# A change to a kernel

A Trainium2 kernel in raw Bass. Each change is traced through the code before it is run; then its result is given, and at the end why.

## The inputs

From the reference program:

~~~python
D_MODEL = 1024
BATCH = 1
SEQ = 256
DEPTH = 1
D_MIX = 512
N_BRANCH = 3
GLA_HEADS = 4
GLA_DK = 64
GLA_DV = 128
GLA_RANK = 16
GLA_TAU = 16.0
GLA_CHUNK = 64
POOL_WINDOWS = (2, 4, 8, 16)
POOL_GROUPS = 4
POOL_GC = D_MIX // POOL_GROUPS
MOBA_HEADS = 8
MOBA_DH = D_MIX // MOBA_HEADS
MOBA_BLOCK = 256
MOBA_TOPK = 3
MOBA_QBLOCK = 128
D_FF = -(-8 * D_MODEL // (3 * 256)) * 256
EPS = 1e-6
NEG = -1e30
IN_SIZES = (GLA_HEADS * GLA_DK, GLA_HEADS * GLA_DK, GLA_HEADS * GLA_DV, GLA_RANK,
            GLA_HEADS * GLA_DV, D_MIX, D_MIX, D_MIX, D_MIX, N_BRANCH * D_MODEL)
D_IN = sum(IN_SIZES)
CHUNK = 64
NEG_BIG = -1e30
HG_HEADS = 8
HG_DK = 128
HG_DV = 128
HG_QK = HG_HEADS * HG_DK
HG_W = HG_HEADS * HG_DV
ML_HEADS = 4
ML_DQK = 128
ML_DV = 256
ML_CONV = 4
ML_QK = ML_HEADS * ML_DQK
ML_W = ML_HEADS * ML_DV
MB_HEADS = 16
MB_P = 64
MB_GROUPS = 4
MB_N = 128
MB_CONV = 4
MB_W = MB_HEADS * MB_P
MB_CONV_DIM = MB_W + 2 * MB_GROUPS * MB_N
D_FF_2 = 2816
FFN_CONV = 3
def setup_inputs(seed=0):
    out = dict(first_inputs(seed))
    for name, value in second_inputs(seed + 1).items():
        if name != "x":
            out[name + "_2"] = value
    return out
def setup_inputs(seed=0):
    import zlib
    import numpy as np
    out = dict(_drawn_inputs(seed))
    spreads = {}
    factors = {'hg_norm_g_2': 7.161,
     'ml_conv_b_2': 8.0,
     'ml_norm_g_2': 7.109,
     'mb_conv_b_2': 6.664,
     'mb_d_2': 4.949,
     'mb_norm_g_2': 3.735,
     'ffn_conv_b_2': 6.475,
     'norm2_g_2': 5.228}
    for name, (base, spread) in spreads.items():
        noise = np.random.default_rng([zlib.crc32(name.encode()), seed]).standard_normal(out[name].shape)
        drawn = base * np.exp(spread * noise) if base else spread * noise
        out[name] = jnp.asarray(drawn.astype(out[name].dtype))
    for name, factor in factors.items():
        out[name] = (out[name] * factor).astype(out[name].dtype)
    return out
~~~

## The kernel

This version passes the check below. Parts that the changes do not touch are left out, as marked.

~~~python
import concourse.bass as bass
from concourse import mybir
from contextlib import ExitStack
import numpy as np
F32 = mybir.dt.float32
F32R = mybir.dt.float32r
I32 = mybir.dt.int32
ACT = mybir.ActivationFunctionType
ALU = mybir.AluOpType
AX = mybir.AxisListType
T = 256
D = 1024
KT = D // 128
FF = 2816
FT = FF // 128
PW = 2048
EPS = 1e-6
NEG = -1e30
RING = 3
LEVELS = [128, 64, 32, 16, 8, 4, 2, 1]
# ... lines 21 to 33 left out
PAIRS1 = (
# ... lines 35 to 43 left out
    + [("T", "none", j, 0) for j in range(4)]
# ... lines 45 to 48 left out
PAIRS2 = (
    [("B", "copy", at + 2 * j, 1.0) for half in ((0, 1), (2, 3)) for at in (HFG, HQ) for j in half]
    + [("A", "copyA", at + j, 4) if at == HI else ("B", "copy", at + 2 * j, 1.0)
       for half in ((0, 1), (2, 3)) for at in (HI, HG) for j in half]
# ... lines 53 to 62 left out
    + [("T", "none", j, 0) for j in range(4)]
)
N1, N2, NF = len(PAIRS1), len(PAIRS2), FT + FT // 2
FFN1 = N1
BLK2 = N1 + NF
FFN2 = BLK2 + N2
NPAIRS = FFN2 + NF
# ... lines 70 to 78 left out
def taken(p):
    who = {"copy": "act_taken", "tanh": "act_taken", "copyA": "act_taken", "copyV": "act_taken", "none": None}.get(PAIR[p][1], "dve_taken")
    act = ("copy", "tanh", "copyA", "copyV")
    return who, sum((PAIR[x][1] in act) == (who == "act_taken") for x in PAIR if x <= p and PAIR[x][1] != "none")
COLS = {}
_n = 0
for _name, _k in (("norm_mix_pre", KT), ("norm_ffn_pre", KT),
                  ("gla_b_g", 2), ("gla_norm", 1), ("pool_scale", 4), ("norm1_g", KT), ("hg_norm", 1),
                  ("ml_norm", 2), ("mb_d", KT), ("mb_norm", KT), ("norm2_g", KT),
# ... lines 88 to 96 left out
def constants():
# ... lines 98 to 102 left out
    for n, half in enumerate(LEVELS[3:]):
        same = (f // (2 * half)) == (e // (2 * half))
        c[:, CLEVEL + (n + 1) * 32:CLEVEL + (n + 2) * 32] = same & (f % (2 * half) < half) & (e % (2 * half) >= half)
# ... lines 106 to 111 left out
    for n in range(20):
        row, half = (n, 64 + n) if n < 16 else (32 + n - 16, 96 + n - 16)
        c[[row, half], CSEL + n] = 1.0
    return c
def causal_mask():
    s, t = np.arange(128)[:, None], np.arange(128)[None, :]
    return np.where(s <= t, 0.0, NEG).astype(np.float32)
def build(nc, *arrays):
    with ExitStack() as ctx:
        program(nc, ctx, *arrays)
def program(nc, ctx, stream, xt, cols, consts, masks, g1w, g2w, poolw, rows_w, rows, gains, out):
    def sb(name, shape, dt=F32):
        return ctx.enter_context(nc.sbuf_tensor(name, shape, dt))
    sems = {}
    def S(name):
        if name not in sems:
            sems[name] = ctx.enter_context(nc.semaphore(name))
        return sems[name]
    raw = sb("raw", [128, RING, PW])
    whi = sb("whi", [128, RING, PW], F32R)
# ... lines 132 to 139 stand in the diff
    P = sb("P", [128, POOL_TILES, T])
    C = sb("C", [128, NCONST])
    CR = sb("CR", [128, 276], F32R)
    PC = sb("PC", [128, NCOLS])
    G1W = sb("G1W", [128, KT * 16])
    RW = sb("RW", [68, 8])
    SC = sb("SC", [128, 128])
    R = sb("R", [36, 7 * T])
    RF = sb("RF", [128, 384], F32R)
    SM = R[0:16, 0:3 * T]
# ... lines 150 to 157 stand in the diff
    ident = C[:, CIDENT:CIDENT + 128]
    def col(name, i=0):
        return PC[:, COLS[name] + i:COLS[name] + i + 1]
    CHUNKS = [(0, 0), (0, 1), (1, 0), (1, 1)]
    def scaled(h, c):
        return P[:, OUT + 4 * h + 2 * c:OUT + 4 * h + 2 * c + 2, :].rearrange("p a t -> p (a t)")
    def chunk(h, c):
        return X[:, h, c * 512:c * 512 + 512]
    block = ctx.enter_context(nc.Block())
    @block.sync
    def _(sp):
        def load(p, slot):
            src = stream[p] if isinstance(p, int) else stream[bass.ds(p, 1), :, :].rearrange("a p n -> p (a n)")
            sp.dma_start(raw[:, slot, :], src).then_inc(arrived[slot], 16)
        for h in range(2):
            sp.dma_start(X[:, h, :], xt[:, h, :]).then_inc(S(f"x_loaded{h}"), 16)
# ... lines 174 to 195 left out
    def bank(n):
        return pm[:, n * 512:(n + 1) * 512]
    def split_hi(act, p, slot, turn):
        act.wait_ge(arrived[slot], turn * 16 + 16)
        if not isinstance(p, int) or p >= RING:
            act.wait_ge(pair_done, p - (RING - 1))
        act.activation(whi[:, slot, :], raw[:, slot, :], ACT.Copy).then_inc(hi_ready, 1)
    def split_lo(dve, p, slot):
        dve.wait_ge(hi_ready, p + 1)
        if not isinstance(p, int) or p >= RING:
            dve.wait_ge(pair_done, p - (RING - 1))
        dve.tensor_tensor(wlo[:, slot, :], raw[:, slot, :], whi[:, slot, :].bitcast(F32), ALU.subtract).then_inc(lo_ready, 1)
    def first_hi(act):
        act.wait_ge(S("first_arrived"), 16)
        act.activation(whi[:, 0, 0:PW // 2], raw[:, 0, 0:PW // 2], ACT.Copy).then_inc(S("first_hi_ready"), 1)
        act.wait_ge(arrived[0], 16)
        act.activation(whi[:, 0, PW // 2:], raw[:, 0, PW // 2:], ACT.Copy).then_inc(hi_ready, 1)
    def first_lo(dve):
        for ready, done, at in ((S("first_hi_ready"), S("first_lo_ready"), slice(0, PW // 2)), (hi_ready, lo_ready, slice(PW // 2, PW))):
            dve.wait_ge(ready, 1)
            dve.tensor_tensor(wlo[:, 0, at], raw[:, 0, at], whi[:, 0, at].bitcast(F32), ALU.subtract).then_inc(done, 1)
    def three_passes(pe, dst, lhs, rhs, first, last, **kw):
# ... lines 218 to 224 stand in the diff
                    pe.wait_ge(S(need), 4 * rewrite + k // 2 + 1)
                if rewrite == 0 and need == "x_hi" and k % 4 == 0:
                    pe.wait_ge(lo_ready if k else S("first_lo_ready"), 1)
# ... lines 228 to 235 stand in the diff
        if rewrite != 0:
            pe.wait_ge(lo_ready, p + 1)
        if rewrite is not None:
            first_pair(pe, slot, rewrite)
            return
        w = [t[:, slot, :] for t in (whi, wlo)]
        if form == "BR1":
            q = p - (FFN1 - 10)
            for g in range(4):
                br = (4 * q + g) % 3
                dst = (pp[slot][:, g * 256:g * 256 + 256] if g < 2
                       else bank(slot)[:, (g - 2) * 256:(g - 2) * 256 + 256])
                for k in range(4):
                    y = [Y[:, 8 * part + br * 4 + k if br < 2 else 16 + 8 * part + k, :] for part in range(2)]
                    at = (g * 4 + k) * 128
                    done = three_passes(pe, dst, [u[:, at:at + 128] for u in w], y, k == 0, k == 3)
            done.then_inc(pair_done, 1)
            return
        x = [XH, XL]
# ... lines 255 to 257 left out
        for half in range(2):
            for k in range(KT):
                dst = pp[slot][:, half * 256:half * 256 + 256]
                if form == "A":
                    lhs = [u[:, k, half * 128:half * 128 + 128] for u in x]
                    rhs = [u[:, k * 256:k * 256 + 256] for u in w]
                else:
                    at = k * 256 + half * 128
                    lhs = [u[:, at:at + 128] for u in w]
                    rhs = ([u[:, k, :] for u in x] if x else [Y[:, base + 8 * part + k, :] for part in range(2)])
                done = three_passes(pe, dst, lhs, rhs, k == 0, k == KT - 1)
        done.then_inc(pair_done, 1)
    def out_pair(pe, p, slot, n, rewrite):
# ... lines 271 to 275 left out
        for kq in range(4):
            for h in range(2):
                if h == 0 and kq % 2 == 0:
                    pe.wait_ge(S("x_hi"), 4 * rewrite + kq // 2 + 1)
                    pe.wait_ge(S("x_lo"), 4 * rewrite + kq // 2 + 1)
                done = token_passes(pe, acc(h, n), slot, kq, h, kq * 512, kq == 0, False)
        done.then_inc(pair_done, 1)
    def out_end(pe, p, rewrite):
        for h in range(2):
            for c in range(2):
                pe.wait_ge(lo_ready, p + c + 1)
                for kq in range(4):
                    k = 4 + kq
                    if h == 0 and c == 0 and kq % 2 == 0:
                        pe.wait_ge(S("x_hi"), 4 * rewrite + k // 2 + 1)
                        pe.wait_ge(S("x_lo"), 4 * rewrite + k // 2 + 1)
                    done = token_passes(pe, acc(h, c), (p + c) % RING, k, h, kq * 512, False, kq == 3)
                done.then_inc(pair_done if h else S("acc_done"), 1)
    def token_passes(pe, dst, slot, k, h, at, first, last):
        t = slice(h * 128, h * 128 + 128)
        pe.matmul(dst, XH[:, k, t], whi[:, slot, at:at + 512], start=first, stop=False, skip_group_check=True)
        pe.matmul(dst, XH[:, k, t], wlo[:, slot, at:at + 512], start=False, stop=False, skip_group_check=True)
        return pe.matmul(dst, XL[:, k, t], whi[:, slot, at:at + 512], start=False, stop=last, skip_group_check=True)
    def evac_act(act, p, spec):
        form, kind, at, arg = spec
        ps = pp[p % RING]
        if kind in ("copy", "tanh", "copyA", "copyV", "conv"):
            act.wait_ge(pair_done, p + 1)
        if kind == "copy":
            act.activation(P[:, at:at + 2, :], ps[:, :].rearrange("p (a t) -> p a t", a=2), ACT.Copy,
                           scale=arg).then_inc(S("act_taken"), 1)
        elif kind == "tanh":
            act.activation(P[:, at:at + 2, :], ps[:, :].rearrange("p (a t) -> p a t", a=2), ACT.Tanh,
                           scale=arg).then_inc(S("act_taken"), 1)
        elif kind == "copyA":
            act.activation(P[:, at:at + arg + 1:arg, :], ps[:, :].rearrange("p (a t) -> p a t", a=2),
                           ACT.Copy).then_inc(S("act_taken"), 1)
        elif kind == "copyV":
            act.activation(mlstm_values()[:, arg::4, 0:256], ps[:, :].rearrange("p (a t) -> p a t", a=2), ACT.Copy).then_inc(S("act_taken"), 1)
        elif kind == "conv":
            for h in range(2):
                act.activation(P[:, at + h, :], ps[:, h * 256:h * 256 + 256], ACT.Identity,
                               bias=col("conv_b", arg + h), scale=col("conv_w", 72 + arg + h)).then_inc(conv_started, 1)
    dve_count = {"conv": 0}
    def evac_dve(dve, p, spec):
        form, kind, at, arg = spec
        ps = pp[p % RING]
        own = (S("dve_taken"), taken(p)[1])
        if kind == "conv":
# ... lines 325 to 327 left out
            for k in (2, 1, 0):
                lag = 3 - k
                for h in range(2):
                    if before[h]:
                        settled(dve, before[h])
                    i = dve.scalar_tensor_tensor(P[:, at + h, lag:], ps[:, h * 256:h * 256 + 256 - lag],
                                                 col("conv_w", 24 * k + arg + h), P[:, at + h, lag:],
                                                 ALU.mult, ALU.add)
# ... lines 336 to 341 left out
        elif kind == "mix2":
            dve.wait_ge(pair_done, p + 1)
            g = GATE2[arg] + 2 * at
            flat = ps[:, :].rearrange("p (a t) -> p a t", a=2)
            dst = HF[:, 2 * at:2 * at + 2, :] if arg == 0 else P[:, g:g + 2, :]
            dve.scalar_tensor_tensor(dst, P[:, g:g + 2, :], 1.0, flat, ALU.add, ALU.mult).then_inc(S("dve_taken"), 1)
            if arg:
                dve.wait_ge(*own)
                i = dve.tensor_tensor(HF[:, 2 * at:2 * at + 2, :], HF[:, 2 * at:2 * at + 2, :], P[:, g:g + 2, :], ALU.add)
# ... lines 351 to 354 left out
        elif kind == "mix1":
            dve.wait_ge(pair_done, p + 1)
            groups = [divmod(4 * at + g, 3) for g in range(4)]
            for g, (m, br) in enumerate(groups):
                src = (ps[:, g * 256:g * 256 + 256] if g < 2
                       else bank(p % RING)[:, (g - 2) * 256:(g - 2) * 256 + 256])
                gt = GATE1 + 8 * br + m
                i = dve.scalar_tensor_tensor(P[:, gt, :] if br else HF[:, m, :], P[:, gt, :], 1.0, src, ALU.add, ALU.mult)
# ... lines 363 to 367 left out
            for g, (m, br) in enumerate(groups):
                if g == 3:
                    dve.wait_ge(*own)
                if br:
                    i = dve.tensor_tensor(HF[:, m, :], HF[:, m, :], P[:, GATE1 + 8 * br + m, :], ALU.add)
# ... lines 373 to 376 left out
    def wait_evac(eng, p, of=("act_taken", "dve_taken")):
# ... lines 378 to 382 left out
        for who, n in found.items():
            if who in of:
                eng.wait_ge(S(who), n)
    chains = {}
    def mark(eng, ins):
        name = "chain_" + chains["names"][id(eng)]
# ... lines 389 to 391 left out
    def settled(eng, n):
        eng.wait_ge(S("chain_" + chains["names"][id(eng)]), n)
    def link(eng, ins):
        settled(eng, mark(eng, ins))
    class Stream:
        def __init__(self, eng, who):
            self.eng, self.who, self.p = eng, who, 0
            chains.setdefault("names", {})[id(eng)] = who
        def start(self):
            for p in range(2):
                if self.who == "act":
                    split_hi(self.eng, p, p, 0)
                elif self.who == "dve":
                    split_lo(self.eng, p, p)
        def ahead(self, p):
            if p + 2 < NPAIRS:
                if self.who == "act":
                    split_hi(self.eng, p + 2, (p + 2) % RING, (p + 2) // RING)
                elif self.who == "dve":
                    split_lo(self.eng, p + 2, (p + 2) % RING)
        def evac(self, p):
            if p in PAIR:
                if self.who == "act":
                    evac_act(self.eng, p, PAIR[p])
                elif self.who == "dve":
                    evac_dve(self.eng, p, PAIR[p])
        def go(self, n=1):
            for _ in range(n):
# ... lines 420 to 422 left out
                if self.who == "pe" and PAIR[p][0] == "T":
                    if PAIR[p][2] < 2:
                        out_pair(self.eng, p, p % RING, PAIR[p][2], self.rewrite)
                    elif PAIR[p][2] == 2:
                        out_end(self.eng, p, self.rewrite)
                elif self.who == "pe":
                    if p - RING in PAIR:
                        who, n = taken(p - RING)
                        self.eng.wait_ge(S(who), n)
                    pair_matmuls(self.eng, p, p % RING, PAIR[p][0], self.rewrite)
                    self.rewrite = None
# ... lines 434 to 438 left out
        def window(self, first, n, rewrite=None):
            assert self.p == first, (self.p, first)
            self.first, self.stop, self.rewrite = first, first + n, rewrite
# ... lines 442 to 447 left out
    def wait_acc(eng, use, n):
        last = (FFN1, BLK2, FFN2, NPAIRS)[use]
        if use in (0, 2) and n >= 2:
            eng.wait_ge(pair_done, last - 1 if n == 2 else last)
        elif n == 3:
            eng.wait_ge(pair_done, last)
        else:
            eng.wait_ge(S("acc_done"), (0, 2, 5, 7)[use] + n + 1)
    def stat(n, i):
        at = 88 + 10 * (n % 3) + i
        return SC[:, at:at + 1]
    POST_NORMS, PRE_NORMS = (1, 3), (0, 2, 4, 5, 6)
    squares = []
    def of_norm(what, n, count):
        kind, turn = ("post", POST_NORMS.index(n)) if n in POST_NORMS else ("pre", PRE_NORMS.index(n))
        return S(f"{kind}_{what}"), (4 if what == "partial" else 2) * turn + count
    def square(act, n, h, c, use=None, loaded=False, updated=None):
        if use is not None:
# ... lines 466 to 472 left out
        at = SQ + 2 * (len(squares) % 2)
        act.activation(P[:, at:at + 2, :].rearrange("p a t -> p (a t)"), acc(h, c) if use is not None else chunk(h, c),
# ... lines 475 to 502 left out
    def norm_bias(dve, n, h):
        dve.wait_ge(*of_norm("partial", n, 2 * h + 1))
        dve.tensor_scalar(stat(n, 4 + h), stat(n, 2 * h), 1.0 / D, EPS, ALU.mult, ALU.add).then_inc(of_norm("bias", n, 0)[0], 1)
# ... lines 506 to 512 left out
    def post_add(dve, n, h, gained, chunks=(0, 1)):
        for c in chunks:
            settled(dve, gained[c])
            dve.scalar_tensor_tensor(chunk(h, c), scaled(h, c), stat(n, 8 + h), chunk(h, c), ALU.mult, ALU.add)\
# ... lines 517 to 545 left out
    def add_dve(dve, use, h, c):
        wait_acc(dve, use, 2 * h + c)
        dve.tensor_tensor(chunk(h, c), chunk(h, c), acc(h, c), ALU.add).then_inc(S("x_updated"), 1)
# ... lines 549 to 562 left out
    def last_scale_act(act, h, c):
        act.wait_ge(S("last_gained"), 2 * h + c + 1)
        act.wait_ge(S("last_scales"), h + 1)
        act.activation(scaled(h, c), scaled(h, c), ACT.Copy, scale=stat(6, 8 + h)).then_inc(S(f"result_ready{h}{c}"), 1)
    def scale_of(h):
        return P[:, 44, h * 128:h * 128 + 128]
    def turn_lo(dve, n, r, gain):
        for k in range(0, KT, 2):
            dve.wait_ge(S("x_hi"), 4 * rewrites[n] + k // 2 + 1)
            for j in range(k, k + 2):
                i = dve.scalar_tensor_tensor(XL[:, j, :], turned(r, j), col(gain, j), XH[:, j, :].bitcast(F32), ALU.mult, ALU.subtract)
            i.then_inc(S("x_lo"), 1)
    def gate_words(part, n):
        return Y[:, 3 * part:3 * part + 3, :].rearrange("p a t -> p (a t)")[:, 0:n]
    def gate_hi(act, raw_w, n):
        act.activation(gate_words(0, n), raw_w, ACT.Copy).then_inc(S("gate_w_hi"), 1)
    def gate_lo(dve, raw_w, n, use):
        dve.wait_ge(S("gate_w_hi"), use)
        dve.tensor_tensor(gate_words(1, n), raw_w, gate_words(0, n).bitcast(F32), ALU.subtract).then_inc(S("gate_w_lo"), 1)
    def gate_rows(pe, dst, m, use):
        pe.wait_ge(S("gate_w_lo"), use)
        for k in range(KT):
# ... lines 585 to 594 stand in the diff
            pe.matmul((bank(0) if to is None else to)[:, 0:width], tile[:, 0:128], tile[:, 0:width], start=True, stop=True)
    IDLE_PASSES = {0: (RF, 384, 18), 2: (CR, 256, 27)}
    def turn_pe(pe, r):
        if r == 0:
            pe.wait_ge(S("scalars_set"), 5)
        elif r == 1:
            pe.wait_ge(S("masks_rounded"), 1)
        if r in IDLE_PASSES:
# ... lines 603 to 609 stand in the diff
                if h == 1 and j % 2:
                    i.then_inc(S("x_turned"), 1)
    def turn_act(act, n, r, gain):
        for j in range(KT):
            if j % 2 == 0:
                act.wait_ge(S("x_turned"), 4 * r + j // 2 + 1)
            i = act.activation(XH[:, j, :], turned(r, j), ACT.Identity, scale=col(gain, j))
            if j % 2:
                i.then_inc(S("x_hi"), 1)
    def load_sqrt(act):
        link(act, act.activation(SC[:, 123:124], SC[:, 125:126], ACT.Sqrt))
    rewrites = {0: 0, 2: 2, 4: 3, 5: 5}
    mixes = {1: 1, 2: 4}
    def lo_part(dve, base, k, scale=1.0):
        dve.wait_ge(S("x_hi"), base + k // 2 + 1)
        dve.scalar_tensor_tensor(XL[:, k:k + 2, :], HF[:, k:k + 2, :], scale, XH[:, k:k + 2, :].bitcast(F32),
                                 ALU.mult, ALU.subtract).then_inc(S("x_lo"), 1)
    def mix_act(act, b, k):
        act.wait_ge(S(f"mixed_ready{b}"), k + 2 if b == 1 else k // 2 + 1)
        act.activation(XH[:, k:k + 2, :], HF[:, k:k + 2, :], ACT.Copy, scale=0.5).then_inc(S("x_hi"), 1)
    eps1, eps4, one, eps16 = (SC[:, 127:128], SC[:, 126:127], SC[:, 125:126], SC[:, 124:125])
    def words(tile, start, n):
        return P[:, :, :].rearrange("p a t -> p (a t)")[:, tile * T + start:tile * T + start + n]
# ... lines 633 to 646 left out
    def blocks(ap, half):
        return ap.rearrange("p a t -> p (a t)").rearrange("p (n w) -> p n w", w=2 * half)
    def a_words(g, h):
        at = score_slot(g, h) * 384
# ... lines 651 to 654 left out
    def gated_a(g):
        return words(g["A"], 0, 1536) if g["A"] is not None else U[:, 0:6, :].rearrange("p a t -> p (a t)")
    def level_mask(n, dt):
        at = CLEVEL + FINE.index(n) * 32
# ... lines 659 to 662 left out
    def scores(r, n):
        w = 128 if n in (1, 2) else 64
        if r == 0:
            at = 1024 * (n % 2)
            return pm[:, at:at + 1024].rearrange("p (h t) -> p h t", h=4)[:, :, 0:w]
# ... lines 668 to 670 left out
    def spread_diagonal(eng, copy, r, blocks):
# ... lines 672 to 678 left out
    def taken_scores(eng, r, n):
        if n in COPIED:
            eng.wait_ge(S("scores_copied"), 3 * r + COPIED.index(n) + 1)
        else:
            eng.wait_ge(S("scores_masked"), 6 * r + FINE.index(n) + 1)
# ... lines 684 to 688 left out
    def gated_pe(pe, r, st):
# ... lines 690 to 728 left out
        o = [[pm[:, 1024 + u * 512 + h * 128:1152 + u * 512 + h * 128] for h in range(4)] for u in range(2)]
        for h in range(4):
            pe.matmul(o[1][h], a_words(g, h)[:, 128:256], g["v"](0, h), start=h == 0, stop=False, skip_group_check=True)
        taken_scores(pe, r, 3)
        pe.wait_ge(S("diagonal_spread"), 4 * r + 4)
        for h in range(4):
            pe.matmul(o[0][h], a_words(g, h)[:, 0:128], g["v"](0, h), start=h == 0, stop=True, skip_group_check=True)
            i = pe.matmul(o[1][h], a_words(g, h)[:, 256:384], g["v"](1, h), start=False, stop=True, skip_group_check=True)
# ... lines 737 to 758 left out
    def gated_act(act, r, st):
        def exponentials(n, r=r):
# ... lines 761 to 764 left out
            half = LEVELS[n]
            d, z = blocks(g["d"], half), blocks(g["z"][n % 2], half)
            act.activation(z[:, :, half:], d[:, :, half:], ACT.Exp, scale=g["scale"]).then_inc(S("gated_exp"), 1)
            act.activation(z[:, :, :half], d[:, :, :half], ACT.Exp, scale=-g["scale"]).then_inc(S("gated_exp"), 1)
        g = gated(r)
        A = gated_a(g).rearrange("p (h j t) -> p h j t", h=4, j=3)
        def copy_scores(n):
            act.wait_ge(S("scores_ready"), 9 * r + n + 1)
            act.wait_ge(S("scores_cleared"), 1 if r == 0 else 2)
            if n == 1:
                i = act.activation(A[:, :, 1, :], scores(r, 1), ACT.Copy)
            elif n == 2:
                i = act.activation(A[0:64, :, 0::2, 64:128], fine_scores(r, 2)[0:64, :, :, :], ACT.Copy)
            else:
                for at in (0, 64):
                    i = act.activation(A[at:at + 32, :, 0::2, at + 32:at + 64], fine_scores(r, 3)[at:at + 32, :, :, :], ACT.Copy)
# ... lines 781 to 798 left out
        spread_diagonal(act, lambda out, src: act.activation(out, src, ACT.Copy), r, (2, 3))
        st.go(1 if r == 0 else 0)
        act.wait_ge(S("gated_o_ready"), r + 1)
        act.activation(HF[:, 4:8, :], pm[:, 1024:2048].rearrange("p (a t) -> p a t", a=4), ACT.Square)\
# ... lines 803 to 817 left out
        act.activation(Y[:, g["y"]:g["y"] + 4, :], P[:, g["o"]:g["o"] + 4, :], ACT.Copy).then_inc(S("gated_y_hi"), 1)
# ... lines 819 to 822 left out
    def gated_gates_dve(dve, r):
# ... lines 824 to 827 left out
        else:
            dve.wait_ge(S("hg_tanh"), 2 * r - 1)
            link(dve, dve.scalar_tensor_tensor(g["q"], z, 1.0, g["q"], ALU.add, ALU.mult))
            dve.wait_ge(S("hg_tanh"), 2 * r)
            link(dve, dve.tensor_scalar(g["k"], g["k"], -0.25, 0.25, ALU.mult, ALU.add))
        dve.scalar_tensor_tensor(z, logits, -1.0, logits, ALU.mult, ALU.min).then_inc(S("gate_abs"), 1)
    def gated_decay_dve(dve, r, tiles):
# ... lines 835 to 839 left out
        for t in range(tiles.start, tiles.stop):
            i = dve.tensor_tensor_scan(g["b"][:, t, :], one.to_broadcast([128, 256]), l[:, t, :], 0.0, ALU.mult, ALU.add)
# ... lines 842 to 846 left out
    def gated_dve(dve, r, st):
# ... lines 848 to 864 left out
        def differences(n, g=g):
            half = LEVELS[n]
            b, d = blocks(g["b"], half), blocks(g["d"], half)
            dve.tensor_tensor(d, b, b[:, :, half - 1:half].to_broadcast(list(b.shape)), ALU.subtract).then_inc(S("gated_diff_ready"), 1)
        if r < 2:
            differences(0)
        for n in range(8):
            half = LEVELS[n]
            z, q, k = blocks(g["z"][n % 2], half), blocks(g["q"], half), blocks(g["k"], half)
            dve.wait_ge(S("gated_exp"), 2 * (8 * r + n) + 2)
            dve.tensor_tensor(z[:, :, half:], z[:, :, half:], q[:, :, half:], ALU.mult).then_inc(S("gated_z_ready"), 1)
            dve.tensor_tensor(z[:, :, :half], z[:, :, :half], k[:, :, :half], ALU.mult).then_inc(S("gated_z_ready"), 1)
# ... lines 877 to 895 left out
        gate, o = P[:, g["r"]:g["r"] + 4, :], P[:, g["o"]:g["o"] + 4, :]
        link(dve, dve.scalar_tensor_tensor(gate, GD(g), 1.0, gate, ALU.add, ALU.mult))
# ... lines 898 to 901 left out
        dve.tensor_reduce(SC[:, 72:80], by_head(HF[:, 4:8, :].rearrange("p a t -> p (a t)")), AX.X, ALU.add).then_inc(S("gated_sums"), 1)
# ... lines 903 to 905 left out
        dve.tensor_tensor(by_head(words(g["o"], 0, 1024)), by_head(pm[:, 1024:2048]), SC[:, 80:88].unsqueeze(2).to_broadcast([128, 8, 128]),
                          ALU.mult).then_inc(S("gated_o_scaled"), 1)
        st.go(1)
        if r == 2:
            for b in range(2):
                dve.wait_ge(S("lm_tanh"), b + 1)
                x = P[:, LQ + 4 * b:LQ + 4 * b + 4, :]
                dve.scalar_tensor_tensor(x, HF[:, 4 * b:4 * b + 4, :], 1.0, x, ALU.add, ALU.mult).then_inc(S("lm_silu"), 1)
        dve.wait_ge(S("gated_o_turned"), r + 1)
        dve.scalar_tensor_tensor(o, pm[:, 1536:2560].rearrange("p (a t) -> p a t", a=4), col(g["gain"]), gate, ALU.mult, ALU.mult)\
# ... lines 916 to 958 left out
    def moba_act(act, st):
        for n in range(10):
# ... lines 961 to 968 left out
            if 1 <= n < 9:
# ... lines 970 to 973 left out
                act.activation(turned_probs(h), bank(2)[:, 0:384], ACT.Copy).then_inc(S("moba_turned_copied"), 1)
# ... lines 975 to 994 left out
    def moba_dve(dve, st):
        for n in range(10):
            if n < 8:
# ... lines 998 to 1001 left out
                dve.scalar_tensor_tensor(p, C[:, CPAST:CPAST + 384], 2.0 ** -(n + 1), bank(n % 2)[:, 0:384],
                                         ALU.mult, ALU.add).then_inc(S("moba_biased"), 1)
# ... lines 1004 to 1050 left out
    def columns_act(act):
        act.wait_ge(S("columns_ready"), 1)
        act.activation(SC[:, 0:8], bank(3)[:, 0:8], ACT.Copy).then_inc(S("columns_copied"), 1)
        act.activation(SC[:, 8:72], bank(4)[:, 0:64], ACT.Copy).then_inc(S("columns_copied"), 1)
        act.activation(SC[:, 112:120], bank(3)[:, 8:16], ACT.Exp, scale=-1.0).then_inc(S("exp_minus_m"), 1)
    def spreads_act(act):
        act.wait_ge(S("rows_negated"), 1)
        for (hi, lo), src in SPREADS:
            for to, frm in SPREAD_COLUMNS:
                act.activation(RF[hi, to], src[:, frm], ACT.Copy).then_inc(S("spread_hi"), 1)
# ... lines 1061 to 1065 left out
    def rows_dve(dve, st):
# ... lines 1067 to 1079 left out
        dve.tensor_tensor_scan(DR[:, 1, :], one[0:16].to_broadcast([16, 256]), DR[:, 3, :], 0.0, ALU.mult, ALU.add).then_inc(S("rows_ready"), 1)
# ... lines 1081 to 1086 left out
    def spread_row(pe, dst, n, last):
        sel = CR[:, 256 + n:257 + n].to_broadcast([128, 128])
        return pe.matmul(dst[:, 0:384], sel, RF[:, :], start=True, stop=last, skip_group_check=True)
# ... lines 1090 to 1092 left out
    def mlstm_out():
        return pm[:, 3 * 512:5 * 512].rearrange("p (u d) -> p u d", u=2)
    def mlstm_pe(pe, st):
        for h in range(5):
            if h < 4:
# ... lines 1098 to 1107 left out
                for at in (0, 256):
                    i = pe.matmul(bank(1)[:, at:at + 128], CR[:, 0:128], CR[:, 128:256], start=False, stop=at == 256, skip_group_check=True)
# ... lines 1110 to 1125 left out
        for h in range(4):
            if h % 2 == 0:
                pe.wait_ge(S("lm_h_scaled"), h // 2 + 1)
            for j in range(2):
                for u in range(2):
                    at = (2 * h + j) * 256 + u * 128
                    i = pe.transpose(pm[:, at:at + 128], HF[:, 2 * h + u, j * 128:j * 128 + 128], ident)
# ... lines 1133 to 1136 left out
        at, temp, last = SILU[n]
        wait_evac(act, X_SLOT[last], ("dve_taken",))
        act.activation(U[:, temp:temp + 4, :], P[:, at:at + 4, :], ACT.Tanh, scale=0.5).then_inc(S("mb_tanh"), 1)
    def silu_dve(dve, n):
        at, temp, _ = SILU[n]
        x = P[:, at:at + 4, :]
        dve.wait_ge(S("mb_tanh"), n + 1)
        dve.scalar_tensor_tensor(x, U[:, temp:temp + 4, :], 1.0, x, ALU.add, ALU.mult).then_inc(S("mb_silu"), 1)
    def mlstm_act(act, st):
# ... lines 1146 to 1153 left out
        def copies(h):
# ... lines 1155 to 1158 left out
            act.activation(HF[:, 2 * h:2 * h + 2, :], o[:, :, 0:256], ACT.Copy).then_inc(S("lm_h_copied"), 1)
            act.activation(SC[:, 88 + h:93 + h:4], o[:, :, 256], ACT.Copy).then_inc(S("lm_h_copied"), 1)
# ... lines 1161 to 1163 left out
        def gains(b):
            act.wait_ge(S("lm_turned"), b + 1)
            t = pm[:, b * 1024:b * 1024 + 1024].rearrange("p (a t) -> p a t", a=4)
            for j in range(2):
                act.activation(HF[:, 4 * b + j:4 * b + 4:2, :], t[:, j::2, :], ACT.Copy, scale=col("ml_norm", j)).then_inc(S("lm_gained"), 1)
# ... lines 1169 to 1193 left out
        for b in range(2):
            act.wait_ge(S("lm_y"), b + 1)
            act.activation(Y[:, 16 + 4 * b:20 + 4 * b, :], HF[:, 4 * b:4 * b + 4, :], ACT.Copy).then_inc(S("lm_y_hi"), 1)
            st.go(1)
    def mlstm_dve(dve, st):
# ... lines 1199 to 1238 left out
        def opened(b):
            t = HF[:, 4 * b:4 * b + 4, :]
            dve.wait_ge(S("lm_gained"), 2 * b + 2)
            dve.scalar_tensor_tensor(t, P[:, LO + 4 * b:LO + 4 * b + 4, :], 1.0, t, ALU.add, ALU.mult).then_inc(S("lm_y"), 1)
# ... lines 1243 to 1256 left out
    def ssd_pe(pe, st):
# ... lines 1258 to 1299 left out
        for g in range(4):
            i = pe.matmul(pm[:, g * 256:g * 256 + 256], CR[:, 256 + g:257 + g].to_broadcast([128, 128]), RF[:, 0:256], start=True, stop=True)
        i.then_inc(S("mb_spread"), 1)
    def ssd_act(act, st):
        st.go(1)
        for g in range(4):
            act.wait_ge(S("mb_bc"), g + 1)
            act.activation(cb_words(g), bank(g % 2)[:, 0:384], ACT.Copy, scale=0.25).then_inc(S("mb_cb"), 1)
        act.wait_ge(S("mb_silu"), 4)
        for n in range(4):
            v, q = divmod(n, 2)
            act.wait_ge(S("mb_xtp"), n + 1)
            act.activation(words(TMP, v * 1024 + q * 512, 512), bank(2 + n % 2), ACT.Copy).then_inc(S("mb_xt"), 1)
# ... lines 1313 to 1335 left out
        act.wait_ge(pair_done, Y0_READ)
        for b in range(2):
            act.wait_ge(S("mb_yn"), b + 1)
            act.activation(Y[:, 4 * b:4 * b + 4, :], P[:, XS + 4 * b:XS + 4 * b + 4, :], ACT.Copy).then_inc(S("mb_y_hi"), 1)
    def ssd_dve(dve, st):
        st.go(1)
        for g in range(4):
            dve.wait_ge(S("mb_cb"), g + 1)
            cb = cb_words(g).rearrange("p (b t) -> p b t", b=3)[:, 0::2, :]
            tri = CR[:, 128:256].bitcast(F32).unsqueeze(1).to_broadcast([128, 2, 128])
            dve.scalar_tensor_tensor(cb, tri, -1.0, cb, ALU.is_ge, ALU.mult).then_inc(S("mb_cb_causal"), 1)
        for h in range(17):
# ... lines 1348 to 1357 left out
            if h in (1, 2):
# ... lines 1359 to 1361 left out
                dve.scalar_tensor_tensor(x, HF[:, 4 * b:4 * b + 4, :], 1.0, x, ALU.add, ALU.mult).then_inc(S("mb_zsilu"), 1)
            if h and h % 2 == 0:
# ... lines 1364 to 1366 left out
                dve.scalar_tensor_tensor(x, x, col("mb_d", t), bank(2 + t % 2)[:, 0:256], ALU.mult, ALU.add).then_inc(S("mb_y"), 1)
# ... lines 1368 to 1372 left out
        for b in range(2):
            at = TMP + 4 * b
            dve.wait_ge(S("mb_squares"), b + 1)
            dve.tensor_tensor(P[:, at:at + 4:2, :], P[:, at:at + 4:2, :], P[:, at + 1:at + 4:2, :], ALU.add).then_inc(S("mb_squares_added"), 1)
# ... lines 1377 to 1379 left out
        link(dve, dve.reciprocal(rsqrt, SM[0:4, 0:256]))
        link(dve, dve.tensor_copy(RF[0:4, 0:256], rsqrt))
        dve.tensor_tensor(RF[64:68, 0:256], rsqrt, RF[0:4, 0:256].bitcast(F32), ALU.subtract).then_inc(S("mb_rsqrt"), 1)
        st.go(1)
        dve.wait_ge(S("mb_spread"), 1)
        for t in range(8):
            x = P[:, XS + t, :]
            i = dve.scalar_tensor_tensor(x, x, col("mb_norm", t), pm[:, (t // 2) * 256:(t // 2) * 256 + 256], ALU.mult, ALU.mult)
            if t % 4 == 3:
                i.then_inc(S("mb_yn"), 1)
            else:
                link(dve, i)
        st.go(1)
        dve.wait_ge(S("mb_yn"), 2)
        for b in range(2):
            dve.wait_ge(S("mb_y_hi"), b + 1)
# ... lines 1396 to 1413 stand in the diff
        first = isinstance(j, int) and j == 0
        last = isinstance(j, int) and j == FT // 2 - 1
        if last:
            for h, c in CHUNKS:
                for kk in range(2):
                    if (h, c) == (0, 0):
                        pe.wait_ge(S("hidden_ready"), FT * b + FT - 1 + kk)
                    done = hidden_passes(pe, acc(h, c), slot, 2 * parity + kk, h, kk * 1024 + c * 512, False, kk == 1)
                if (h, c) != (1, 1):
                    done.then_inc(S("acc_done"), 1)
            done.then_inc(pair_done, 1)
            return
        for kk in range(2):
            pe.wait_ge(S("hidden_ready"), 2 * j + (FT * b + 1 + kk))
            for h, c in CHUNKS:
                done = hidden_passes(pe, acc(h, c), slot, 2 * parity + kk, h, kk * 1024 + c * 512, first and kk == 0, False)
        done.then_inc(pair_done, 1)
    def hidden_passes(pe, dst, slot, y, h, at, first, last):
        t = slice(h * 128, h * 128 + 128)
        pe.matmul(dst, Y[:, y, t], whi[:, slot, at:at + 512], start=first, stop=False, skip_group_check=True)
        pe.matmul(dst, Y[:, y, t], wlo[:, slot, at:at + 512], start=False, stop=False, skip_group_check=True)
        return pe.matmul(dst, Y[:, 4 + y, t], whi[:, slot, at:at + 512], start=False, stop=last, skip_group_check=True)
# ... lines 1436 to 1459 stand in the diff
        if prev is not None:
# ... lines 1461 to 1474 stand in the diff
                act.wait_ge(S("up_taps"), 3 * g + 3)
                act.activation(th, cg, ACT.Tanh, scale=0.5).then_inc(S("up_tanh"), 1)
            act.wait_ge(S("up_product"), n)
            act.activation(Y[:, par, :], pr, ACT.Copy).then_inc(S("hidden_hi"), 1)
    def dve_turn(dve, b, p, slot, turn, prev, late):
        if prev is not None:
# ... lines 1481 to 1487 stand in the diff
                    lag = 2 - k
                    for c, src, off in ((cg, gate, 0), (cu, value, 22)):
                        if k == 0:
                            dve.wait_ge(S("up_taps"), 3 * g + (2 if off else 1))
                        i = dve.scalar_tensor_tensor(c[:, lag:], src[:, 0:256 - lag], fcol("ffn_conv_w", g + (44 * k + off)),
                                                     c[:, lag:], ALU.mult, ALU.add)
                        i.then_inc(S("up_taken" if k == 0 and off else "up_taps"), 1)
        if late is not None:
            g2, par2 = late
            dve.wait_ge(S("hidden_hi"), g2 + (FT * b + 1))
            dve.tensor_tensor(Y[:, 4 + par2, :], temps(par2 % 2)[1], Y[:, par2, :].bitcast(F32), ALU.subtract)\
               .then_inc(S("hidden_ready"), 1)
        if turn is not None:
            split_lo(dve, p + 2, slot)
        if prev is not None:
            dve.wait_ge(S("up_tanh"), n)
            if b:
                dve.wait_ge(S("up_taken"), g + 1)
            dve.scalar_tensor_tensor(pr, th, 1.0, cg if b else gate, ALU.add, ALU.mult).then_inc(S("up_gated"), 1)
            dve.wait_ge(S("up_gated"), n)
            dve.scalar_tensor_tensor(pr, pr, 0.5, cu if b else value, ALU.mult, ALU.mult).then_inc(S("up_product"), 1)
    def ffn_side(eng, b, turn_fn):
        f = F0[b]
        def turn(n, g=None, late=None):
            at = f + n + 2
            turn_fn(eng, b, f + n, at % RING, at // RING if at < NPAIRS and n < 32 else None,
                    None if g is None else (g, (f + n - 1) % RING, g % 4), None if late is None else (late, late % 4))
        turn(0)
        turn(1, 0)
        turn(2, 1, 0)
        turn(3, 2, 1)
        turn(4, 3, 2)
        with eng.Fori(0, 4) as i:
            for j, (g, late) in enumerate(((None, 3), (4, None), (5, 4), (None, 5), (6, None), (7, 6))):
                n = 5 + j
                at = f + n + 2
                turn_fn(eng, b, i * 6 + (f + n), at % RING, i * 2 + at // RING,
                        None if g is None else (i * 4 + g, (f + n - 1) % RING, g % 4),
                        None if late is None else (i * 4 + late, late % 4))
        turn(29, None, 19)
        turn(30, 20)
        turn(31, 21, 20)
        turn(32, None, 21)
# ... lines 1531 to 1592 left out
    def _(act):
# ... lines 1594 to 1600 left out
        split_hi(act, 1, 1, 0)
# ... lines 1602 to 1604 left out
        gate_hi(act, G1W[:, :], KT * 16)
        act.wait_ge(S("consts_loaded"), 16)
        act.activation(CR[:, 0:128], ident, ACT.Copy).then_inc(S("ident_rounded"), 1)
        st.go(2)
        act.wait_ge(S("g1_ready"), 1)
        act.activation(SM[0:16, 0:256], bank(4)[0:16, 0:256], ACT.Copy).then_inc(S("g1_copied"), 1)
# ... lines 1611 to 1627 left out
        act.activation(CR[:, 128:256], P[:, MASKS, 0:128], ACT.Copy).then_inc(S("masks_rounded"), 1)
        act.activation(CR[:, 256:276], C[:, CSEL:CSEL + 20], ACT.Copy).then_inc(S("masks_rounded"), 1)
# ... lines 1630 to 1638 left out
        act.dma_start(words(ROWS_W, 0, KT * 68), rows_w).then_inc(S("rows_w_loaded"), 16)
# ... lines 1640 to 1649 left out
        split_hi(act, BLK2 + 1, (BLK2 + 1) % RING, (BLK2 + 1) // RING)
# ... lines 1651 to 1654 left out
        act.wait_ge(pair_done, BLK2)
        gate_hi(act, words(ROWS_W, 0, KT * 68), KT * 68)
# ... lines 1657 to 1694 left out
    def _(dve):
# ... lines 1696 to 1711 left out
        gate_lo(dve, G1W[:, :], KT * 16, 1)
# ... lines 1713 to 1749 left out
        gate_lo(dve, words(ROWS_W, 0, KT * 68), KT * 68, 2)
# ... lines 1751 to 1906 left out
~~~

## The check

Each version is built for the chip and then run in the instruction-level simulator with its race detector on. The run must end, and the outputs must be finite and agree with the reference within bounds. A version can fail by a data race, a semaphore race, a deadlock, NaN or inf, wrong values, a read of memory that it has not written, or a refusal by the build. The simulator fills memory that was never written with NaN and refuses most reads of bytes that still belong to an earlier tile.

## Change 1, to the kernel above

~~~diff
--- before.py
+++ after.py
@@ -132,8 +132,8 @@
     wlo = sb("wlo", [128, RING, PW], F32R)
     X = sb("X", [128, 2, D])
     HF = sb("HF", [128, KT, T])
-    XH = sb("XH", [128, KT, T], F32R)
-    XL = sb("XL", [128, KT, T], F32R)
+    XX = sb("XX", [128, 2, KT, T], F32R)
+    XH, XL = XX[:, 0, :, :], XX[:, 1, :, :]
     y_at = nc.sbuf_base
     Y = sb("Y", [128, 32, T], F32R)
     U = nc.alloc_sbuf_tensor_at("U", [128, 16, T], F32, offset=y_at + 16 * T * 4)
@@ -150,8 +150,9 @@
     LR = R[32:36, 0:6 * T].rearrange("p (a t) -> p a t", a=6)
     DR = R[0:16, 3 * T:7 * T].rearrange("p (a t) -> p a t", a=4)
     G2W, PLW = U[0:16, 4:5, :].rearrange("p a t -> p (a t)"), U[:, 6:8, :].rearrange("p a t -> p (a t)")
-    pp = [ctx.enter_context(nc.psum_tensor(f"pp{i}", [128, 512], F32)) for i in range(RING)]
-    pm = ctx.enter_context(nc.psum_tensor("pm", [128, 5 * 512], F32))
+    ps = ctx.enter_context(nc.psum_tensor("ps", [128, 8 * 512], F32))
+    pp = [ps[:, i * 512:(i + 1) * 512] for i in range(RING)]
+    pm = ps[:, RING * 512:8 * 512]
     arrived = [S(f"weights_arrived{i}") for i in range(RING)]
     hi_ready, lo_ready, pair_done = (S(n) for n in ("hi_ready", "lo_ready", "pair_done"))
     conv_started = S("conv_started")
@@ -218,7 +219,9 @@
         for n, (a, b) in enumerate(((lhs[0], rhs[0]), (lhs[0], rhs[1]), (lhs[1], rhs[0]))):
             done = pe.matmul(dst, a, b, start=first and n == 0, stop=last and n == 2, **kw)
         return done
-    def first_pair(pe, slot, rewrite):
+    def first_pair(pe, slot, rewrite, main=None, rest=None):
+        if main is None:
+            main = rest = [pp[slot][:, half * 256:half * 256 + 256] for half in range(2)]
         for need, passes in (("x_hi", ((whi, XH), (wlo, XH))), ("x_lo", ((whi, XL),))):
             for k in range(KT):
                 if k % 2 == 0:
@@ -228,8 +231,8 @@
                 for half in range(2):
                     at = k * 256 + half * 128
                     for w, x in passes:
-                        done = pe.matmul(pp[slot][:, half * 256:half * 256 + 256], w[:, slot, at:at + 128], x[:, k, :],
-                                         start=need == "x_hi" and k == 0 and half == 0 and w is whi,
+                        done = pe.matmul((main if x is XH else rest)[half], w[:, slot, at:at + 128], x[:, k, :],
+                                         start=need == "x_hi" and k == 0 and (half == 0 or main is not rest) and w is whi,
                                          stop=need == "x_lo" and k == KT - 1, skip_group_check=True)
         done.then_inc(pair_done, 1)
     def pair_matmuls(pe, p, slot, form, rewrite=None):
@@ -585,10 +588,8 @@
             w = [gate_words(part, KT * m)[:, k * m:k * m + m] for part in range(2)]
             i = three_passes(pe, dst, w, (XH[:, k, :], XL[:, k, :]), k == 0, k == KT - 1)
         return i
-    def free_bank(r, n):
-        return pp[({1: FFN1, 3: FFN2}[r] + n) % RING]
     def turned(r, j):
-        banks = (bank(3), bank(1), bank(0), free_bank(r, 1)) if r in (1, 3) else (bank(1), bank(2), bank(3), bank(4))
+        banks = (bank(3), bank(1), bank(0), pp[2]) if r in (1, 3) else (bank(1), bank(2), bank(3), bank(4))
         return banks[j // 2][:, (j % 2) * 256:(j % 2) * 256 + 256]
     def idle_passes(pe, tile, width, n, to=None):
         for _ in range(n):
@@ -603,7 +604,7 @@
             idle_passes(pe, *IDLE_PASSES[r])
         for h in range(2):
             if r == 1 and h:
-                idle_passes(pe, CR, 256, 18, free_bank(r, 2))
+                idle_passes(pe, CR, 256, 18, pp[1])
             pe.wait_ge(S("x_scaled"), 2 * r + h + 1)
             for j in range(KT):
                 i = pe.matmul(turned(r, j)[:, h * 128:h * 128 + 128], X[:, h, j * 128:j * 128 + 128], scale_of(h), start=True, stop=True)
@@ -1396,18 +1397,32 @@
             dve.tensor_tensor(Y[:, 8 + 4 * b:12 + 4 * b, :], P[:, XS + 4 * b:XS + 4 * b + 4, :], Y[:, 4 * b:4 * b + 4, :].bitcast(F32),
                               ALU.subtract).then_inc(S("mb_y_done"), 1)
     F0 = [FFN1, FFN2]
-    def up_pe(pe, b, p, slot, g, rewrite=None):
+    JOINED = (True, False)
+    def up_banks(par):
+        return ps[:, (par % 2) * 1024:(par % 2) * 1024 + 1024].rearrange("p (h r t) -> p h r t", h=2, r=2)
+    def up_whole(b, g):
+        return not JOINED[b] or g is None or (isinstance(g, int) and g == FT - 1)
+    def up_pe(pe, b, p, slot, g, par, rewrite=None):
         pe.wait_ge(lo_ready, p + 1)
         if not (isinstance(g, int) and g < 2):
-            pe.wait_ge(S("up_taken" if b else "up_product"), g - 1)
+            if JOINED[b]:
+                pe.wait_ge(S("up_added"), g + (sum(JOINED[:b]) * (FT - 1) - 1))
+            else:
+                pe.wait_ge(S("up_taken" if b else "up_product"), g - 1)
+        banks = up_banks(par)
+        main = [banks[:, half, 0, :] for half in range(2)]
         if rewrite is not None:
-            first_pair(pe, slot, rewrite)
+            first_pair(pe, slot, rewrite, main, main if up_whole(b, g) else [banks[:, half, 1, :] for half in range(2)])
             return
         for half in range(2):
             for k in range(KT):
                 at = k * 256 + half * 128
-                done = three_passes(pe, pp[slot][:, half * 256:half * 256 + 256], [u[:, slot, at:at + 128] for u in (whi, wlo)],
-                                    [u[:, k, :] for u in (XH, XL)], k == 0, k == KT - 1)
+                w = [u[:, slot, at:at + 128] for u in (whi, wlo)]
+                if up_whole(b, g):
+                    done = three_passes(pe, main[half], w, [XH[:, k, :], XL[:, k, :]], k == 0, k == KT - 1)
+                else:
+                    pe.matmul(main[half], w[1], XH[:, k, :], start=k == 0, stop=False, skip_group_check=True)
+                    done = pe.matmul(banks[:, half, :, :], w[0], XX[:, :, k, :], start=False, stop=k == KT - 1, skip_group_check=True)
         done.then_inc(pair_done, 1)
     def down_pe(pe, b, p, slot, j, parity):
         pe.wait_ge(lo_ready, p + 1)
@@ -1436,24 +1451,32 @@
     def ffn_pe(pe, b, rewrite):
         f = F0[b]
         for g in range(2):
-            up_pe(pe, b, f + g, (f + g) % RING, g, rewrite if g == 0 else None)
-        up_pe(pe, b, f + 2, (f + 2) % RING, 2)
-        up_pe(pe, b, f + 3, (f + 3) % RING, 3)
+            up_pe(pe, b, f + g, (f + g) % RING, g, g, rewrite if g == 0 else None)
+        up_pe(pe, b, f + 2, (f + 2) % RING, 2, 2)
+        up_pe(pe, b, f + 3, (f + 3) % RING, 3, 3)
         down_pe(pe, b, f + 4, (f + 4) % RING, 0, 0)
         with pe.Fori(0, 4) as i:
             p, s = i * 6 + (f + 5), f + 5
-            up_pe(pe, b, p, s % RING, i * 4 + 4)
-            up_pe(pe, b, p + 1, (s + 1) % RING, i * 4 + 5)
+            up_pe(pe, b, p, s % RING, i * 4 + 4, 0)
+            up_pe(pe, b, p + 1, (s + 1) % RING, i * 4 + 5, 1)
             down_pe(pe, b, p + 2, (s + 2) % RING, i * 2 + 1, 1)
-            up_pe(pe, b, p + 3, (s + 3) % RING, i * 4 + 6)
-            up_pe(pe, b, p + 4, (s + 4) % RING, i * 4 + 7)
+            up_pe(pe, b, p + 3, (s + 3) % RING, i * 4 + 6, 2)
+            up_pe(pe, b, p + 4, (s + 4) % RING, i * 4 + 7, 3)
             down_pe(pe, b, p + 5, (s + 5) % RING, i * 2 + 2, 0)
-        up_pe(pe, b, f + 29, (f + 29) % RING, 20)
-        up_pe(pe, b, f + 30, (f + 30) % RING, 21)
+        up_pe(pe, b, f + 29, (f + 29) % RING, 20, 0)
+        up_pe(pe, b, f + 30, (f + 30) % RING, 21, 1)
         down_pe(pe, b, f + 31, (f + 31) % RING, 9, 1)
         down_pe(pe, b, f + 32, (f + 32) % RING, 10, 0)
     def temps(par):
         return [P[:, 16 + 4 * par + n, :] for n in range(4)]
+    def up_sums(par):
+        return P[:, 24 + 2 * (par % 2):26 + 2 * (par % 2), :]
+    def up_inputs(b, g, par):
+        if up_whole(b, g):
+            return [up_banks(par)[:, half, 0, :] for half in range(2)]
+        return [up_sums(par)[:, half, :] for half in range(2)]
+    def up_summed(eng, b, g):
+        eng.wait_ge(S("up_added"), g + (sum(JOINED[:b]) * (FT - 1) + 1))
     def fcol(name, k):
         return PC[:, COLS[name] + k:COLS[name] + k + 1] if isinstance(k, int) else PC[:, bass.ds(k + COLS[name], 1)]
     def act_turn(act, b, p, slot, turn, prev, late):
@@ -1461,14 +1484,19 @@
             g, ps_slot, par = prev
             n = g + (FT * b + 1)
             th, pr, cg, cu = temps(par % 2)
-            gate, value = pp[ps_slot][:, 0:256], pp[ps_slot][:, 256:512]
+            gate, value = up_inputs(b, g, par)
             act.wait_ge(pair_done, p)
+            if not up_whole(b, g):
+                act.activation(up_sums(par), up_banks(par)[:, :, 1, :], ACT.Copy).then_inc(S("up_rest"), 1)
+                if turn is not None:
+                    split_hi(act, p + 2, slot, turn)
+                up_summed(act, b, g)
             if b == 0:
                 act.activation(th, gate, ACT.Tanh, scale=0.5).then_inc(S("up_tanh"), 1)
             else:
                 act.activation(cg, gate, ACT.Identity, bias=fcol("ffn_conv_b", g), scale=fcol("ffn_conv_w", g + 88)).then_inc(S("up_conv"), 1)
                 act.activation(cu, value, ACT.Identity, bias=fcol("ffn_conv_b", g + 22), scale=fcol("ffn_conv_w", g + 110)).then_inc(S("up_conv"), 1)
-        if turn is not None:
+        if turn is not None and (prev is None or up_whole(b, prev[0])):
             split_hi(act, p + 2, slot, turn)
         if prev is not None:
             if b:
@@ -1481,7 +1509,11 @@
             g, ps_slot, par = prev
             n = g + (FT * b + 1)
             th, pr, cg, cu = temps(par % 2)
-            gate, value = pp[ps_slot][:, 0:256], pp[ps_slot][:, 256:512]
+            gate, value = up_inputs(b, g, par)
+            if not up_whole(b, g):
+                dve.wait_ge(S("up_rest"), g + (sum(JOINED[:b]) * (FT - 1) + 1))
+                dve.tensor_tensor(up_sums(par), up_sums(par), up_banks(par)[:, :, 0, :], ALU.add).then_inc(S("up_added"), 1)
+                up_summed(dve, b, g)
             if b:
                 dve.wait_ge(S("up_conv"), 2 * g + 2)
                 for k in (1, 0):
~~~

### Trace

1. Inventory.
 - `XH`, `XL` become views of one tensor `XX` [128, 2, 8, 256] F32R.
 - `pp0..2` and `pm` become views of one 8-bank `ps`; `pp[i]` is bank i, `bank(n)` is ps bank 3+n.
 - `first_pair` gains `main`/`rest` destinations and a changed `start` rule.
 - `turned` and the idle passes use fixed `pp[2]` and `pp[1]`.
 - `up_pe` gets `par`, two bank pairs (0,1 and 2,3), a 512-column joined matmul, and a wait on `up_added`.
 - `ffn_pe` passes `par`; `up_sums` uses P tiles 24..27.
 - `act_turn` and `dve_turn` gain a copy, an add, semaphores `up_rest` and `up_added`, and an earlier `split_hi`.

2. Space and views. `XX` is 2·8·256·4 = 16384 bytes per partition, the sum of the old pair, so `y_at` does not move. PSUM was 3+5 banks and is 8 now. `evac_act` and `evac_dve` assign a local `ps`, and neither needs the outer one. Slices of AP views keep their shapes.

3. Joined operand legality. `XX[:, :, k, :]` is [128, 2, 256], 512 moving columns. `banks[:, half, :, :]` is 512 contiguous fp32 starting on a bank boundary: one bank exactly. The Trainium skill's TensorE page allows 128×512 moving and output within one bank. Legal.

4. Written bits of a joined pair, g = 2, banks 0 and 1. At k=0 `pe.matmul(main[half], w[1], XH..., start=k == 0` clears the whole bank and sets columns 0..255. The joined matmul then has `start=False`: columns 0..255 accumulate whi·XH, columns 256..511 have clear bits and are overwritten by whi·XL. For k=1..7 both accumulate. The sum is wlo·XH + whi·XH + whi·XL, the old three passes.

5. `first_pair` at b=0, g=0. `rest` is a different list, so `start` is true for both halves at k=0 with whi, clearing banks 0 and 1. XL passes later land in columns 256..511 with clear bits and overwrite first. The main columns never see `stop=True`; the Trainium skill's PSUM page gives `last_mm` no effect, and `skip_group_check=True` is set. The mLSTM code closes bank(1) with `stop=at == 256` only, leaving its first part likewise. No failure here.

6. `first_pair` at b=1, g=0. `JOINED[1]` is False, so `up_whole` gives True and `rest` is the same list as `main`. `(half == 0 or main is not rest)` is then true only for half 0. But half 1 lies in bank 1, not in bank 0, and the start of half 0 does not clear bank 1. Does `main[1]` (bank 1, columns 0..255) accumulate onto stale data? It depends on the bits left there.

7. Last writers of bank 1 before FFN2. T pairs write `acc`; `turned(3, j)` uses ps banks 6, 4, 3 and 2; the idle pass to `pp[1]` runs only for `r == 1`. The remaining writers are block 2's ordinary pairs in `pair_matmuls`. There half 0 is computed first, then half 1 issues `three_passes(..., k == 0, ...)` into columns 256..511. That second start clears the whole bank, and only columns 256..511 get bits again. So columns 0..255 of bank 1 hold stale data but clear bits. Any slot-1 pair of this form leaves that state, whichever index it has.

8. Consequence. The first whi·XH matmul into `main[1]` finds clear bits, overwrites and sets them; wlo and XL accumulate after it. The value is right, although it rests on the earlier half order. Step 6's question closes with correct values. The old `first_pair` already needs whole-bank clearing, since its half 1 had no start. The list lines for the end of `PAIRS2` are partly left out; the mix2 pairs read `ps[:, :]` as two 256-column halves, matching the generic loop.

9. `first_pair` with defaults (BLK2, block 1): `main = rest`, both halves in one bank, start on half 0 only, as before.

10. Turned banks against up pairs. g=0 writes banks 0,1; turned occupies 6,4,3,2. g=1 writes 2,3, which still hold turned values. `first_pair` waits `x_hi` and `x_lo` up to `4*rewrite + 4` (k=6), and those increments follow the reads by `turn_act` and `turn_lo`. Closed. For turned's write to `pp[2]` and the idle pass to `pp[1]`: out pairs waited for all `x_hi` of the mix, which derives from every mix evacuation, so those banks are drained.

11. Does bank 3 overlap `acc`? The definition of `acc` is left out. Idle passes default to `bank(0)`, the same ps bank 3, and at r=2 run around the FFN1 accumulators' evacuation, which indicates bank(0) is outside `acc`.

12. Bank reuse at b=0. g=2 waits `up_added >= 1`, g=3 waits 2, g=12 waits 11, g=21 waits 20. g's banks were last read for g-2 by ACT's rest copy and DVE's add; `up_added` = g-1 follows both, because DVE waits `up_rest`. That also keeps ACT and DVE off one bank at the same time. At b=1, `up_taken >= g-1` covers g-2. The `par` arguments 0,1,2,3 for g=4,5,6,7 agree with `g % 4`, and 20,21 give 0,1.

13. Counts. g=0..20 add once each, total 21 = FT-1; g=21 is whole on all three engines. Loop g reaches 19 and is not an int, so it is joined at b=0. `sum(JOINED[:0])` is 0. Every increment is by one engine, and each next add is ordered behind the prior wait.

14. Deadlock? ACT: copy, `split_hi` (needs `pair_done >= p`, already met), then `up_added`. DVE: `up_rest`, add, `up_added`, late part on an earlier `hidden_hi`, `split_lo` on `hi_ready` p+3, already issued by ACT. At g=21 `split_hi` runs in the old place exactly once. No cycle.

15. `up_sums` reuse. ACT's copy for g+2 comes after its wait `up_product` for g+1, itself behind DVE's reads of g's gate and value. RAW inside DVE is covered by `up_summed(dve, ...)`, and ACT's tanh by its own. Temps use tiles 16..23, sums 24..27: disjoint.

16. Other tenants of tiles 24..27 during FFN1. `SQ`, `OUT` and `ROWS_W` values are left out. Norm squares and scaled results precede or follow the FFN; the `rows_w` DMA position cannot be placed from the printed lines. Nothing printed shows an overlap.

17. Weighing. No fault is established. The riskiest access is the unstarted `main[1]` in bank 1 at FFN2's first pair, closed by `three_passes(pe, dst, lhs, rhs, k == 0, k == KT - 1)` for half 1 of the last ordinary slot-1 pair, which leaves columns 0..255 with clear bits. Residual risk is wrong values there, or a hidden user of tiles 24..27. The forecast is a pass.

Verdict before the run: it passes the check (chance of passing: 75 in 100).

### Result

The version passed the check. It also gave the right result on a Trainium2 chip.

## Why change 1 passed

A near version was refused by the build:

~~~text
AssertionError: tensor_tensor: in0 and in1 cannot both be in PSUM; an instruction reads at most one non-scalar input from PSUM (copy one to SBUF first)
  line 1772, in _: ffn_side(dve, 0, dve_turn)
  line 1547, in ffn_side: turn(1, 0)
  line 1544, in turn: turn_fn(eng, b, f + n, at % RING, at // RING if at < NPAIRS and n < 32 else None,
  line 1514, in dve_turn: dve.tensor_tensor(up_sums(par), banks[:, :, 0, :], banks[:, :, 1, :], ALU.add).then_inc(S("up_added"), 1)
~~~

From that version to this one:

~~~diff
--- before.py
+++ after.py
@@ -1486,7 +1486,9 @@
             th, pr, cg, cu = temps(par % 2)
             gate, value = up_inputs(b, g, par)
-            if up_whole(b, g):
-                act.wait_ge(pair_done, p)
-            else:
+            act.wait_ge(pair_done, p)
+            if not up_whole(b, g):
+                act.activation(up_sums(par), up_banks(par)[:, :, 1, :], ACT.Copy).then_inc(S("up_rest"), 1)
+                if turn is not None:
+                    split_hi(act, p + 2, slot, turn)
                 up_summed(act, b, g)
             if b == 0:
@@ -1495,5 +1497,5 @@
                 act.activation(cg, gate, ACT.Identity, bias=fcol("ffn_conv_b", g), scale=fcol("ffn_conv_w", g + 88)).then_inc(S("up_conv"), 1)
                 act.activation(cu, value, ACT.Identity, bias=fcol("ffn_conv_b", g + 22), scale=fcol("ffn_conv_w", g + 110)).then_inc(S("up_conv"), 1)
-        if turn is not None:
+        if turn is not None and (prev is None or up_whole(b, prev[0])):
             split_hi(act, p + 2, slot, turn)
         if prev is not None:
@@ -1510,7 +1512,6 @@
             gate, value = up_inputs(b, g, par)
             if not up_whole(b, g):
-                banks = up_banks(par)
-                dve.wait_ge(pair_done, p)
-                dve.tensor_tensor(up_sums(par), banks[:, :, 0, :], banks[:, :, 1, :], ALU.add).then_inc(S("up_added"), 1)
+                dve.wait_ge(S("up_rest"), g + (sum(JOINED[:b]) * (FT - 1) + 1))
+                dve.tensor_tensor(up_sums(par), up_sums(par), up_banks(par)[:, :, 0, :], ALU.add).then_inc(S("up_added"), 1)
                 up_summed(dve, b, g)
             if b:
~~~

The likeliest place to break was the sum of the two halves of a joined pair. After the joined matmul, both halves lie in PSUM: `banks[:, half, 0, :]` holds the XH products and `banks[:, half, 1, :]` holds whi·XL. The near version gave both to one `dve.tensor_tensor(up_sums(par), banks[:, :, 0, :], banks[:, :, 1, :], ALU.add)`. The build refused it: an instruction reads at most one non-scalar input from PSUM. The Trainium skill's PSUM page states the same limit for VectorE and adds that the chip reads the second input as zeros without an error. Past the builder, whi·XL would therefore likely be lost (not run).

This version first has ACT run `act.activation(up_sums(par), up_banks(par)[:, :, 1, :], ACT.Copy)`. The DVE add then takes `up_sums(par)` from SBUF and only `up_banks(par)[:, :, 0, :]` from PSUM. The wait on `up_rest`, at g + 1 for b = 0, orders the copy before the add. It also keeps ACT's copy and DVE's add off the same banks at the same time. Each reader of the sum then passes `up_summed`. The old code gave each DVE instruction only one tensor input from PSUM, `gate` or `value`.

The trace in hindsight. Step 12 comes closest: it follows the rest copy, `up_rest` and the add, and rightly finds that `up_added` = g-1 frees the banks of g-2. No step tests the new DVE add against the one-PSUM-input limit; step 3 checks only the matmul operands, so the trace's closing choice of riskiest access misses the near version's fault. The recount holds: 21 adds, loop g up to 19, sums in tiles 24..27 beside temps in 16..23. Step 11 infers `acc` from the idle passes, step 16 rests on omitted tile constants, and steps 7 and 10 lean partly on omitted lists and mix lines. The simulator pass and the correct chip result settle those doubts for these runs, including `main[1]` without a start.

To carry over. When a change splits a PSUM result into parts that VectorE must add, count the tensor inputs each new instruction reads from PSUM. If one part is copied to SBUF first, check the wait between copy and add.
